# A change to a kernel

A Trainium2 kernel in raw Bass. Each change is traced through the code before it is run; then its result is given, and at the end why.

## The inputs

From the reference program:

~~~python
D_MODEL = 1024
BATCH = 1
SEQ = 256
DEPTH = 2
CTX_LEN = 256
GRID_W = 64
N_MIXERS = 3
NORM_EPS = 1e-6
F32 = jnp.float32
RW_HEAD = 64
RW_HEADS = D_MODEL // RW_HEAD
RW_DECAY_LORA = max(32, int(round(1.8 * D_MODEL ** 0.5 / 32)) * 32)
RW_AAA_LORA = max(32, int(round(1.8 * D_MODEL ** 0.5 / 32)) * 32)
RW_MV_LORA = max(32, int(round(1.3 * D_MODEL ** 0.5 / 32)) * 32)
RW_GATE_LORA = max(32, int(round(0.6 * D_MODEL ** 0.8 / 32)) * 32)
RW_LN_EPS = 64e-5
HY_ORDER = 2
HY_SHORT = 3
HY_EMB = 33
HY_BANDS = (HY_EMB - 1) // 2
HY_FILTER_HIDDEN = 64
HY_INNER_MLPS = 2
HY_FAST_DECAY = 0.3
HY_SLOW_DECAY = 1.5
HY_TARGET = 1e-2
MLA_HEADS = 16
MLA_NOPE = 64
MLA_ROPE = 32
MLA_V = 64
MLA_Q_LORA = 384
MLA_KV_LORA = 256
MLA_SCALE = (MLA_NOPE + MLA_ROPE) ** -0.5
MLA_Q_BLOCK = 128
ROPE_BASE = 10000.0
MOE_GROUPS = 4
MOE_PER_GROUP = 8
MOE_EXPERTS = MOE_GROUPS * MOE_PER_GROUP
MOE_TOPK = 2
MOE_HIDDEN = 512
MOE_ROWS = 256
~~~

The reference program's inputs, by name, type and shape:

~~~text
x: float32 [1, 256, 1024]
c: float32 [1, 1024]
ctx: float32 [1, 256, 1024]
c_ctx: float32 [1024]
ada_w: float32 [2, 1024, 6144]
ada_b: float32 [2, 6144]
norm_g: float32 [2, 2, 1024]
final_g: float32 [1024]
rw_mix: float32 [1, 6, 1024]
rw_wrkv: float32 [1, 3, 1024, 1024]
rw_wo: float32 [1, 1024, 1024]
rw_w0: float32 [1, 2, 1024]
rw_w1: float32 [1, 2, 1024, 64]
rw_w2: float32 [1, 2, 64, 1024]
rw_a0: float32 [1, 2, 1024]
rw_a1: float32 [1, 2, 1024, 64]
rw_a2: float32 [1, 2, 64, 1024]
rw_g1: float32 [1, 1024, 160]
rw_g2: float32 [1, 160, 1024]
rw_kk: float32 [1, 1024]
rw_ka: float32 [1, 1024]
rw_rk: float32 [1, 16, 64]
rw_lnw: float32 [1, 1024]
rw_lnb: float32 [1, 1024]
rw_v0: float32 [0, 1024]
rw_v1: float32 [0, 1024, 32]
rw_v2: float32 [0, 32, 1024]
hy_w_in: float32 [1, 1024, 3072]
hy_b_in: float32 [1, 3072]
hy_conv_w: float32 [1, 3, 3072]
hy_conv_b: float32 [1, 3072]
hy_f_w1: float32 [1, 33, 64]
hy_f_b1: float32 [1, 64]
hy_f_freq: float32 [1, 64]
hy_f_wi: float32 [1, 2, 64, 64]
hy_f_bi: float32 [1, 2, 64]
hy_f_w3: float32 [1, 64, 4096]
hy_skip: float32 [1, 2, 1024]
hy_w_out: float32 [1, 1024, 1024]
hy_b_out: float32 [1, 1024]
mla_w_down: float32 [0, 1024, 672]
mla_q_norm: float32 [0, 384]
mla_kv_norm: float32 [0, 256]
mla_w_uq: float32 [0, 384, 1536]
mla_w_ukv: float32 [0, 256, 2048]
mla_w_o: float32 [0, 1024, 1024]
moe_router: float32 [2, 1024, 36]
moe_router_b: float32 [2, 36]
moe_w_gate: float32 [2, 32, 1024, 512]
moe_w_up: float32 [2, 32, 1024, 512]
moe_w_down: float32 [2, 32, 512, 1024]
~~~

## The kernel

This version passes the check below. Parts that the changes do not touch are left out, as marked.

~~~python
import math
from contextlib import ExitStack
import numpy as np
import concourse.bass as bass
from concourse import mybir
F32 = mybir.dt.float32
I32 = mybir.dt.int32
U32 = mybir.dt.uint32
ALU = mybir.AluOpType
ACT = mybir.ActivationFunctionType
AX = mybir.AxisListType
P = 128
D = 1024
L = 256
KT = D // P
TT = L // P
NORM_EPS = 1e-6
EXPERTS, GROUPS, PER_GROUP, HIDDEN = 32, 4, 8, 512
# ... lines 19 to 21 left out
PAIRS = EXPERTS // 2
def constants():
# ... lines 24 to 44 left out
    at, cols = {}, 0
    for name, m in parts.items():
        at[name] = cols
        cols += m.shape[1]
    return at, np.concatenate([np.asarray(m, np.float32) for m in parts.values()], 1)
CONST_AT, CONST_ARRAY = constants()
N_CONST = CONST_ARRAY.shape[1]
class Shared:
    def __init__(self, nc, ctx, arena_cols):
        self.nc, self.ctx = nc, ctx
        self.const = ctx.enter_context(nc.sbuf_tensor("const", [P, N_CONST], F32))
        self.x_res = ctx.enter_context(nc.sbuf_tensor("x_res", [P, TT, D], F32))[:, :, :]
        self.cond = ctx.enter_context(nc.sbuf_tensor("cond", [P, KT], F32))[:, :]
        self.arena = ctx.enter_context(nc.sbuf_tensor("arena", [P, arena_cols], F32))
        self.banks = ctx.enter_context(nc.psum_tensor("banks", [P, 8, 512], F32))
        self.psum = [self.banks[:, b] for b in range(8)]
        self.cols = arena_cols
        self.at = 0
# ... lines 63 to 65 left out
    def sem(self, name):
        self.sems.append(self.nc.alloc_semaphore(name=name))
        return self.sems[-1]
# ... lines 69 to 72 left out
    def take(self, *shape):
        n = int(np.prod(shape))
        assert self.at + n <= self.cols, (self.at, n, self.cols)
        v = self.arena[:, self.at:self.at + n]
        self.at += n
        names = " ".join(f"a{i}" for i in range(len(shape)))
        if len(shape) > 1:
            v = v.rearrange(f"p ({names}) -> p {names}", **{f"a{i}": s for i, s in enumerate(shape)})
        return v
FIRST = 2 * D
# ... lines 83 to 85 left out
        self.s, self.ins, self.mods = s, ins, mods
# ... lines 87 to 91 left out
        self.bias_in, self.sum_done, self.row_ready, self.row_out = (s.sem(n) for n in ("ada_b_in", "ada_sum", "ada_row", "ada_row_out"))
# ... lines 93 to 133 left out
class LaterModulation:
    PIECES = 3
    HALF = KT // 2
    def __init__(self, s, ins, mods):
        self.s, self.ins, self.mods = s, ins, mods
# ... lines 139 to 141 left out
        self.w_in, self.bias_in, self.row_out = (s.sem(n) for n in ("later_w_in", "later_b_in", "later_out"))
# ... lines 143 to 148 left out
    def load(self, sp, m, k, open_done, open_dve):
        ada = self.ins["ada_w"].rearrange("l (p t) n -> l p t n", t=KT)
        piece, half = divmod(k, 2)
        layer, cols = self.place(m, piece)
        if m or k:
            before = (m, f"h{k - 1}") if k else (m - 1, "h5")
            sp.wait_ge(open_done, OPEN.done(*before))
            if half == 0:
                sp.wait_ge(open_dve, OPEN.taken(*before)[1])
        if half == 0:
            sp.dma_start(self.bias[0:1, 0:self.width(piece)], self.ins["ada_b"][layer, cols].unsqueeze(0)).then_inc(self.bias_in, 16)
        for g in range(self.HALF):
            sp.dma_start(self.w[g][:, 0:self.width(piece)], ada[layer, :, half * self.HALF + g, cols]).then_inc(self.w_in, 16)
    def products(self, pe, m, k, bank):
        piece, half = divmod(k, 2)
        pe.wait_ge(self.w_in, 16 * self.HALF * (2 * self.PIECES * m + k + 1))
# ... lines 165 to 173 left out
HEAD = 64
RW_LN_EPS = 64e-5
# ... lines 176 to 181 stand in the diff
        self.xk, self.xv = s.take(KT, TOK), s.take(KT, TOK)
        self.xr = s.take(KT, L)
        self.wl, self.al = s.take(TOK), s.take(TOK)
        self.gl = s.take(2, L)
        self.oT = s.take(CH, L)
        self.chv = s.take(9, CH)
# ... lines 188 to 194 stand in the diff
    nc = s.nc
    s.at = r.after
    hT = s.take(KT * 2, L + 2)
    xx = s.take(KT * 2, L)
    xw, xa = s.take(KT, TOK), s.take(KT, TOK)
# ... lines 200 to 210 left out
    first = FirstModulation(s, ins, mods, s.arena[:, 0:6 * FIRST])
    tok_in, vec_in, rows_in, w_in = s.sem("tok_in"), s.sem("vec_in"), s.sem("chrow_in"), s.sem("lora_in")
    sq_done, var_done, root_done, xn_ready = s.sem("sq_done"), s.sem("var_done"), s.sem("root1"), s.sem("xn_ready")
    scale_ready, xnT_done, hT_ready = s.sem("scale_ready"), s.sem("xnT_done"), s.sem("hT_ready")
# ... lines 215 to 232 left out
    with nc.Block(name="rwkv_inputs", no_gpsimd_drain=True) as block:
        @block.sync
        def _(sp):
            first.load_conditions(sp)
            sp.dma_start(ctxn, ins["ctx"].rearrange("b (i p) d -> p (b i) d", p=P)).then_inc(tok_in, 16)
            sp.dma_start(s.x_res, ins["x"].rearrange("b (i p) d -> p (b i) d", p=P)).then_inc(tok_in, 16)
            sp.dma_start(ng, ins["norm_g"][0, 0].rearrange("(p t) -> p t", t=KT)).then_inc(vec_in, 16)
            sp.dma_start(mix, ins["rw_mix"][0].rearrange("n (p t) -> p n t", t=KT)).then_inc(vec_in, 16)
            vecs = [ins["rw_w0"][0, 0], ins["rw_w0"][0, 1], ins["rw_a0"][0, 0], ins["rw_a0"][0, 1], ins["rw_kk"][0],
                    ins["rw_ka"][0], ins["rw_lnw"][0], ins["rw_lnb"][0], ins["rw_rk"][0].rearrange("h k -> (h k)")]
            for n, v in enumerate(vecs):
                sp.dma_start(rows[n * CH:(n + 1) * CH, :], v.rearrange("(m p) -> m p", p=P)).then_inc(rows_in, 16)
            first.load_weights(sp)
            for z in range(2):
                sp.dma_start(w1[:, :, z], ins["rw_w1"][0, z].rearrange("(p t) r -> p t r", t=KT)).then_inc(w_in, 16)
                sp.dma_start(a1[:, :, z], ins["rw_a1"][0, z].rearrange("(p t) r -> p t r", t=KT)).then_inc(w_in, 16)
            sp.dma_start(g1, ins["rw_g1"][0].rearrange("(p t) r -> p t r", t=KT)).then_inc(w_in, 16)
            first.wait_stored(sp)
            for i in range(2):
                sp.dma_start(sc[:, i], mods[0, 1 - i, D:2 * D].rearrange("(p t) -> p t", t=KT)).then_inc(vec_in, 16)
                sp.dma_start(sh[:, i], mods[0, 1 - i, 0:D].rearrange("(p t) -> p t", t=KT)).then_inc(vec_in, 16)
        @block.scalar
        def _(act):
            first.sigmoid(act)
            act.wait_ge(tok_in, 32)
            for n, (src, i) in enumerate(tiles):
                act.activation(junk, src[:, i], ACT.Square, accum_out=stat[:, n:n + 1])
                act.drain()
            act.sem_inc(sq_done, 1)
            act.wait_ge(var_done, 1)
            act.activation(stat, stat, ACT.Sqrt).then_inc(root_done, 1)
            first.store(act)
            act.wait_ge(scale_ready, 1)
            for k, t in enumerate(turn_order):
                act.wait_ge(xnT_done, k + 1)
                for i in range(2):
                    act.activation(hT[:, t * 2 + i, 1:L + 1], s.psum[t][:, i * L:(i + 1) * L], ACT.Identity,
                                   bias=sh[:, i, t:t + 1], scale=sc[:, i, t:t + 1]).then_inc(hT_ready, 1)
            act.wait_ge(lora_done, 1)
            act.activation(r.wl, s.psum[0][:, :], ACT.Tanh)
            act.wait_ge(lora_done, 2)
            act.activation(r.al, s.psum[1][:, :], ACT.Copy)
            act.wait_ge(lora_done, 3)
            act.activation(r.gl[:, 0], s.psum[2][:, 0:L], ACT.Sigmoid)
            act.activation(r.gl[0:RW_GATE - P, 1], s.psum[2][0:RW_GATE - P, L:2 * L], ACT.Sigmoid)
        @block.tensor
        def _(pe):
# ... lines 280 to 292 left out
            pe.wait_ge(hT_ready, 2 * KT)
# ... lines 294 to 305 left out
        def _(dve):
# ... lines 307 to 324 left out
            dve.wait_ge(hT_ready, 2 * KT)
# ... lines 326 to 334 left out
        def _(pool):
            pool.wait_ge(xx_ready, 1)
            to = lambda t: r.xv[:, t].rearrange("p (i c) -> p i c", i=2)
            for t in range(KT):
                pool.tensor_scalar(to(t), xx[:, t * 2:t * 2 + 2], mix[:, which["v"], t:t + 1], None, ALU.mult)
            pool.drain()
# ... lines 341 to 349 stand in the diff
def open_order():
    order = []
# ... lines 352 to 385 left out
class BankUses:
    def __init__(self, order, first_bank, banks, by_vector):
        self.place = {use: i for i, use in enumerate(order)}
        self.first_bank, self.banks = first_bank, banks
# ... lines 390 to 393 left out
    def done(self, m, name):
        return self.place[m, name] + 1
    def taken(self, m, name):
        i = self.place[m, name]
        return self.kind[i], self.nth[i]
    def before(self, m, name):
        i = self.place[m, name] - self.banks
# ... lines 401 to 409 stand in the diff
    ka1 = s.take(CH)
# ... lines 411 to 419 stand in the diff
    cum = [s.take(TOK) for _ in range(2)]
    mid, end = [s.take(STEPS) for _ in range(2)], [s.take(STEPS) for _ in range(2)]
    fargs = s.take(2, STEPS)
    fade = [s.take(2, STEPS) for _ in range(2)]
    V2, Bt, Kt = s.take(STEPS, P), s.take(STEPS, P), s.take(STEPS, P)
# ... lines 425 to 427 left out
    x_flat = s.x_res.rearrange("p a b -> p (a b)")
    Z1, Z2, S1b, S2b = (x_flat[:, n * 512:(n + 1) * 512] for n in range(4))
    S1, S2 = s.take(2, BLK, C), s.take(2, BLK, C)
    X = s.take(2, BLK, C)
    N16, R16 = s.take(272), s.take(272)
# ... lines 433 to 446 stand in the diff
             "h_ready", "g_done", "gs_ready", "u_done", "us_ready", "hy_done", "y_done", "y_ready",
             "y_var", "y_root", "yn_ready", "o_done")
    (kr_in, v_in, ka_ready, open_done, open_act, open_dve, inv_done, inv_act, inv_dve,
     sq_ready, dec_ready, ex_ready, av_read, bsum_ready, bon_ready, feat_ready, mask_ready,
     m_ready, sel_ready, turned_in, base_ready, spread_ready, turned_out, start_ready,
     h_ready, g_done, gs_ready, u_done, us_ready, hy_done, y_done, y_ready,
     yvar, yroot, yn_ready, o_done) = (s.sem(n) for n in names)
    open_taken, inv_taken = {"act": open_act, "dve": open_dve}, {"act": inv_act, "dve": inv_dve}
    def rows(n):
        return slice(n * C, (n + 1) * C)
    def flat(v):
        return v.rearrange("p a b -> p (a b)")
# ... lines 459 to 470 left out
        at = j * C if j < HALF else L + (j - HALF) * 2 * C
        return AR[par][z][:, at:at + C]
    def r_of(par, z, j):
        at = L + (j - HALF) * 2 * C + C
        return AR[par][z][:, at:at + C]
    def ar_of(par, z, j):
        at = L + (j - HALF) * 2 * C
# ... lines 478 to 493 left out
    with nc.Block(name="rwkv_heads", no_gpsimd_drain=True) as block:
        @block.sync
        def _(sp):
# ... lines 497 to 513 left out
            for m in ROUNDS[:-1]:
                n = m + 1
                if 0 <= m < CH:
                    later.load(sp, m, 0, open_done, open_dve)
                for slot in range(SLOTS):
                    if slot == 2 and 0 <= n and n + 1 < CH:
                        sp.wait_ge(open_done, OPEN.done(n, "a1"))
                        load_first(n + 1)
                    if slot == 13 and 0 <= n and n + 1 < CH:
                        sp.wait_ge(open_done, OPEN.done(n, "v"))
# ... lines 524 to 539 stand in the diff
                pool.wait_ge(mask_ready, 2 * n + half + 1)
                if (n, half) != (0, 0):
                    pool.wait_ge(inv_done, INVERSE.done(*((n, "z2c") if half else (n - 1, "z2l"))))
# ... lines 543 to 547 left out
            def keys(n):
                pool.wait_ge(ka_ready, 1)
                pool.wait_ge(open_act, OPEN.taken(n, "a1")[1])
                if n:
                    pool.wait_ge(open_done, OPEN.done(n - 1, "kl"))
# ... lines 553 to 555 left out
                pool.wait_ge(open_act, OPEN.taken(n, "k")[1])
# ... lines 557 to 559 left out
                if n >= 3:
                    pool.wait_ge(open_done, OPEN.done(n - 3, "rows"))
# ... lines 562 to 565 left out
                pool.wait_ge(open_act, OPEN.taken(n, "rg")[1])
# ... lines 567 to 576 left out
        def _(pe):
# ... lines 578 to 603 left out
            def gate(n):
# ... lines 605 to 711 left out
            def level_two_z(n, half):
                pe.wait_ge(inv_act, INVERSE.taken(n, "s1" + "cl"[half])[1])
                level(n, "z2" + "cl"[half], lambda z, b: M2[:, b], lambda z, b: s1b[:, b])
            def level_two(n, half):
                pe.wait_ge(inv_act, INVERSE.taken(n, "s2" + "cl"[half])[1])
                pe.wait_ge(inv_dve, INVERSE.taken(n, "z2" + "cl"[half])[1])
                level(n, "x" + "cl"[half], lambda z, b: (z2, s2b)[z][:, b], lambda z, b: (s2b, z2)[z][:, b])
            def chain_state(m, j):
                par = m % 2
                pe.wait_ge(h_ready, STEPS * m + j + 1)
# ... lines 722 to 729 left out
            def chain_solve(m, j):
                if j == 0:
                    pe.wait_ge(inv_act, INVERSE.taken(m, "xc")[1])
                    pe.wait_ge(open_act, OPEN.taken(m, "kc")[1])
                if j == HALF:
                    pe.wait_ge(inv_act, INVERSE.taken(m, "xl")[1])
                    pe.wait_ge(open_act, OPEN.taken(m, "kl")[1])
                    pe.wait_ge(open_act, OPEN.taken(m, "vl")[1])
                pe.wait_ge(gs_ready, STEPS * m + j + 1)
# ... lines 739 to 748 left out
            def chain_close(m, j):
                pe.wait_ge(us_ready, STEPS * m + j + 1)
                if j < STEPS - 1:
                    for z in range(2):
                        for h in range(2):
                            o = slice(h * C, (h + 1) * C)
                            mm = pe.matmul(s.psum[5 + z][rows(h), 2 * C:3 * C], Bt[rows(z), j, o], U[rows(z), o], start=False, stop=True)
                    mm.then_inc(hy_done, 1)
                if j >= HALF:
                    for h in range(2):
                        for z in range(2):
# ... lines 760 to 765 stand in the diff
                chain, now, early, behind = 0 <= m < CH, 0 <= n < CH, q < CH, m >= 1
                for slot in range(SLOTS):
                    j, phase = divmod(slot, 3)
# ... lines 769 to 836 left out
                    if early and slot == 23:
                        project(q, "rg", (6, 7))
                        gate(q)
                    if now and slot == 23:
# ... lines 841 to 846 stand in the diff
                act.wait_ge(open_done, OPEN.done(n, name))
                return s.psum[OPEN.bank(n, name)]
            def read_inverse(n, name):
                act.wait_ge(inv_done, INVERSE.done(n, name))
                return s.psum[INVERSE.bank(n, name)]
            def turn(n, name, dst, half):
                if n:
                    act.wait_ge(hy_done, (STEPS - 1) * (n - 1) + (STEPS - 1 if half else HALF))
                act.activation(flat(dst[:, half * HALF:(half + 1) * HALF]), read(n, name)[:, :], ACT.Copy).then_inc(open_act, 1)
# ... lines 856 to 862 left out
            def keys(n):
                bank = read(n, "k")
                act.activation(kk, bank[:, :], ACT.Square, scale=vec(4, n)).then_inc(sq_ready, 1)
                act.activation(kT, bank[:, :], ACT.Copy).then_inc(open_act, 1)
            def norm(n):
                act.activation(kk, read(n, "norm")[:, :], ACT.Sqrt).then_inc(open_act, 1)
            def receptance(n):
                bank = read(n, "rg")
                if n >= 3:
                    act.wait_ge(o_done, n - 2)
# ... lines 873 to 875 left out
                act.activation(rT, bank[:, 0:L], ACT.Copy).then_inc(open_act, 1)
# ... lines 877 to 888 left out
            def values(n):
                bank = read(n, "v")
                if n >= 2:
                    act.wait_ge(o_done, n - 1)
                for z in range(2):
                    act.activation(steps(VV, z), chunks(bank[:, :]), ACT.Copy)
                act.activation(vL[n % 2], bank[:, L:TOK], ACT.Copy).then_inc(open_act, 1)
# ... lines 896 to 943 left out
            def total(m, piece):
# ... lines 945 to 950 left out
                layer, cols = later.place(m, piece)
# ... lines 952 to 1020 left out
        def _(dve):
# ... lines 1022 to 1027 left out
            def decay_centre(n, z):
# ... lines 1029 to 1037 left out
                last = STEPS - 1
# ... lines 1039 to 1121 left out
            def base_small(n):
# ... lines 1123 to 1125 left out
                first, low, second = corner(R16, 2)
# ... lines 1127 to 1129 left out
                tmp = part[:, 0:8].rearrange("p (q i) -> p q i", q=4)
# ... lines 1131 to 1139 left out
            def base_level(size, tmp):
                first, low, second = corner(R16, size)
# ... lines 1142 to 1249 left out
            for m in ROUNDS:
                n, q = m + 1, m + 2
                chain, now, early, behind = 0 <= m < CH, 0 <= n < CH, q < CH, m >= 1
                for slot in range(SLOTS):
# ... lines 1254 to 1319 left out
                        modulate(m, 5)
                    if now and slot == 22:
# ... lines 1322 to 1361 stand in the diff
        places = ((2, 0), (0, 2))[layer]
        self.wg = []
        for block in places:
            s.at = block * KT * HIDDEN * 2
            self.wg.append([s.take(KT, HIDDEN) for _ in range(2)])
        s.at = 3 * KT * HIDDEN * 2
# ... lines 1368 to 1375 left out
        sem = lambda n: s.nc.alloc_semaphore(name=f"{layer}_{n}")
# ... lines 1377 to 1379 left out
        self.vec_in, self.router_in, self.gate_in = sem("vec_in"), sem("router_in"), sem("gate_in")
    def mod_row(self, mods, k):
        return mods[self.layer, 0, k * D:(k + 1) * D]
    def load_rows(self, sp, ins, mods):
        by_tile = lambda v: v.rearrange("(p t) -> p t", t=KT)
        sp.dma_start(self.sc, by_tile(self.mod_row(mods, 4))).then_inc(self.vec_in, 16)
        sp.dma_start(self.sh, by_tile(self.mod_row(mods, 3))).then_inc(self.vec_in, 16)
        sp.dma_start(self.ng, by_tile(ins["norm_g"][self.layer, 1])).then_inc(self.vec_in, 16)
        sp.dma_start(self.router, ins["moe_router"][self.layer].rearrange("(p t) n -> p t n", t=KT)).then_inc(self.router_in, 16)
        sp.dma_start(self.router_b, ins["moe_router_b"][self.layer].partition_broadcast(P)).then_inc(self.router_in, 16)
    def load(self, sp, ins, kind, e, j, par=0):
        src, tiles, dst, sem = {"gate": ("moe_w_gate", KT, self.wg[par][j], self.wg_in[par][j]),
# ... lines 1392 to 1395 left out
    def load_pair(self, sp, ins, kind, first=0, par=0):
        for j in range(2):
            self.load(sp, ins, kind, first + j, j, par)
def expert_layer(s, experts, ins, mods, hyena=None):
# ... lines 1400 to 1403 left out
    s.at = experts.large
# ... lines 1405 to 1407 left out
    xT = s.take(KT, P)
# ... lines 1409 to 1411 left out
    assert s.at <= 2 * experts.large
    s.at = experts.small
    xT1 = acc[:, 0].rearrange("p (k q) -> p k q", k=KT)
    shift_wide = y.rearrange("p (k q) -> p k q", k=KT)
    router_s = s.take(KT, GROUPS + EXPERTS)
    const_b = s.take(GROUPS + EXPERTS)
# ... lines 1418 to 1424 stand in the diff
    logit = s.take(TT, GROUPS + EXPERTS)
    glog = s.take(TT, 8)
# ... lines 1427 to 1430 left out
    tmp = s.take(TT, EXPERTS)
# ... lines 1432 to 1443 left out
    G, U, X0, X1 = s.psum[0:4]
    OUT = s.psum[4:8]
# ... lines 1446 to 1448 left out
    vec_in, router_in, gate_in = experts.vec_in, experts.router_in, experts.gate_in
    squares_done, var_done, root_done = s.sem(q + "squares"), s.sem(q + "var"), s.sem(q + "root")
    scale_ready, shift_ready, router_ready = s.sem(q + "scale"), s.sem(q + "shift"), s.sem(q + "router")
    turned, turned_dve, turned_act = s.sem(q + "turned"), s.sem(q + "turned_dve"), s.sem(q + "turned_act")
    const_done, logits_done = s.sem(q + "const"), s.sem(q + "logits")
# ... lines 1454 to 1458 left out
    gate_done, up_done, down_done = s.sem(q + "gate"), s.sem(q + "up"), s.sem(q + "down")
    silu_ready, h_ready, hT_done, hT_ready = s.sem(q + "silu"), s.sem(q + "h"), s.sem(q + "hTd"), s.sem(q + "hT")
    y_ready, scat_done = s.sem(q + "y"), s.sem(q + "scat")
    out_read, gated, added = s.sem(q + "out_read"), s.sem(q + "gated"), s.sem(q + "added")
    def flat(v):
        return v.rearrange("p a b -> p (a b)")
    with nc.Block(name=f"experts{experts.layer}", no_gpsimd_drain=True) as block:
        @block.sync
        def _(sp):
            def after(i, par):
# ... lines 1469 to 1475 left out
            sp.dma_start(gate_b, experts.mod_row(mods, 5).partition_broadcast(P)).then_inc(gate_in, 16)
# ... lines 1477 to 1489 left out
            with sp.Fori(0, EXTRA // 2) as m:
                with sp.If(n_extra > m * 2):
                    sp.wait_ge(scat_done, m * 4 + 4 * PAIRS)
                    for j in range(2):
                        e = sp.value_load(extra_i[0:1, bass.ds(m * 2 + j, 1)], min_val=0, max_val=EXPERTS - 1)
                        experts.load(sp, ins, "gate", e, j, 1)
                        experts.load(sp, ins, "up", e, j)
                        experts.load(sp, ins, "down", e, j)
        def gather(pe, i, par):
            pe.wait_ge(sel_ready, i + 1)
            if isinstance(i, int) and i == 0:
                pe.wait_ge(hx_ready, TT)
            for k in range(KT):
                for t in range(TT):
                    mm = pe.matmul((X0, X1)[k // 4][:, k % 4 * P:(k % 4 + 1) * P], hx[:, t, k * P:(k + 1) * P],
                                   sel[par][:, t].rearrange("p a b -> p (a b)"), start=(t == 0), stop=(t == TT - 1))
            mm.then_inc(gath_done, 1)
# ... lines 1507 to 1531 left out
        def down_product(pe, i, last=False):
            pe.wait_ge(hT_ready, i + 1)
            if not last:
# ... lines 1535 to 1538 left out
            for half, bank in enumerate((X0, X1)):
                for t in range(HK):
                    for j in range(2):
# ... lines 1542 to 1551 stand in the diff
            NL = GROUPS + EXPERTS
            for t, banks in enumerate(((X0, X1), (OUT[0], OUT[1]))):
# ... lines 1554 to 1570 stand in the diff
                mm = pe.matmul(G[:, EXPERTS:2 * EXPERTS], s.c("ones" if t == 0 else "before"), member[:, t],
                               start=(t == 0), stop=(t == TT - 1))
            for t in range(TT):
                mm = pe.matmul(G[:, 2 * EXPERTS:3 * EXPERTS], s.c("ones"), member[:, t],
                               start=(t == 0), stop=(t == TT - 1))
            mm.then_inc(rank_done, 1)
# ... lines 1577 to 1588 stand in the diff
            with pe.Fori(0, PAIRS // 2 - 2) as n:
                pair(n * 2 + 2, 0, n + 2)
# ... lines 1591 to 1597 stand in the diff
                with pe.If(n_extra > m * 2):
                    i = m + PAIRS
                    gather(pe, i, 0)
                    gate_product(pe, i, 1, m + (PAIRS // 2 + 1))
                    up_product(pe, i)
# ... lines 1603 to 1609 stand in the diff
        def turned_rows(eng, tiles, i):
            eng.wait_ge(gath_done, i + 1)
            for k in tiles:
                src = (X0, X1)[k // 4][:, k % 4 * P:(k % 4 + 1) * P]
                if k < 4:
                    op = eng.tensor_scalar(xT[:, k], src, sc[:, k:k + 1], sh[:, k:k + 1], ALU.mult, ALU.add)
# ... lines 1616 to 1625 stand in the diff
            act.activation(y[:, 512:D], X1[:, :], ACT.Copy).then_inc(y_ready, 1)
        @block.scalar
        def _(act):
            for t in range(TT):
                act.activation(acc[:, 1, :], s.x_res[:, t], ACT.Square, accum_out=small[:, t, 0:1])
# ... lines 1631 to 1637 left out
            op.then_inc(turned_act, 1)
            act.wait_ge(rstd_ready, 1)
            for t in range(TT):
                act.activation(hx[:, t].rearrange("p (k q) -> p q k", k=KT), s.x_res[:, t].rearrange("p (q k) -> p q k", k=KT),
# ... lines 1642 to 1644 left out
                act.activation(glog[:, t, 4:8], glog[:, t, 0:4], ACT.Exp, bias=small[:, t, 3:4],
                               accum_out=small[:, t, 4:5])
            act.activation(small[:, :, 6:7], small[:, :, 5:6], ACT.Exp)
# ... lines 1648 to 1660 stand in the diff
            with act.Fori(0, EXTRA // 2) as m:
                with act.If(n_extra > m * 2):
# ... lines 1663 to 1669 stand in the diff
            at = slot_of[:, :, two].unsqueeze(3).to_broadcast([P, TT, 2, CAP])
            wt = weight_of[:, :, two].unsqueeze(3).to_broadcast([P, TT, 2, CAP])
            io = iota[:, 0:CAP].unsqueeze(1).unsqueeze(1).to_broadcast([P, TT, 2, CAP])
# ... lines 1673 to 1675 left out
        def hidden_rows(dve, i):
            dve.wait_ge(silu_ready, i + 1)
            dve.wait_ge(up_done, i + 1)
            dve.tensor_tensor(h, U[:, :], sg, ALU.mult).then_inc(h_ready, 1)
# ... lines 1680 to 1682 left out
        def _(dve):
# ... lines 1684 to 1689 left out
            dve.wait_ge(router_in, 32)
            NL = GROUPS + EXPERTS
            dve.tensor_tensor(router_s, router, sc.unsqueeze(2).to_broadcast([P, KT, NL]), ALU.mult).then_inc(router_ready, 1)
# ... lines 1693 to 1696 left out
            dve.tensor_copy(xT[:, 4:8].rearrange("p a b -> p (a b)"), X1[:, :]).then_inc(turned_dve, 1)
# ... lines 1698 to 1704 left out
            for t in range(TT):
                dve.wait_ge(logits_done, t + 1)
# ... lines 1707 to 1799 left out
            def pair(i, par, last=False):
                if not (isinstance(i, int) and i == 0):
                    dve.wait_ge(hT_done, i)
                if not last:
                    select_slots(dve, i + 1, 1 - par)
                if isinstance(i, int) and i == 0:
                    find_extras()
                    take_extras(range(0, 2))
                if isinstance(i, int) and i == 1:
                    take_extras(range(6, EXTRA))
                    count_extras()
                hidden_rows(dve, i)
                if not last:
                    copy_turned(dve, i + 1)
# ... lines 1814 to 1845 left out
        def _(pool):
            for k in range(4):
                c = slice(k % 2 * 512, (k % 2 + 1) * 512)
                pool.wait_ge(gated, k + 1)
                pool.tensor_tensor(s.x_res[:, k // 2, c], s.x_res[:, k // 2, c], acc[:, k // 2, c], ALU.add)
            pool.drain()
            pool.sem_inc(added, 1)
# ... lines 1853 to 1874 left out
class HyenaTensors:
    SLOTS = 2
    def __init__(self, s, experts):
        self.ring = s.arena[:, experts.large * 2:experts.large * 3].rearrange("p (b t n) -> p b t n", b=2, t=KT)
        s.at = experts.large * 5 + TT * D + 2 * 2 * D
# ... lines 1880 to 1885 left out
        s.at = self.constants - 2 * P
        self.rows, self.rows2 = s.take(P), s.take(P)
        sem = lambda n: s.nc.alloc_semaphore(name="hy_" + n)
# ... lines 1889 to 1908 left out
def hyena_layer(s, hy, experts, ins, mods):
    nc = s.nc
    BLK = HY_BLK
    SLOTS = hy.SLOTS
# ... lines 1913 to 1923 left out
    s.at = 0
    window = s.take(TT, D)
    hT = s.take(KT, L)
    up = [s.take(L + 2) for _ in range(2)]
# ... lines 1928 to 1933 left out
    s.at = experts.large
    u = s.take(BLK, L)
    tmp = s.take(2, D)
    assert s.at <= 2 * experts.large
    s.at = 3 * experts.large
# ... lines 1939 to 1945 left out
    gate, b_out = tmp[:, 0], tmp[:, 1]
    w_out = hy.ring.rearrange("p b t n -> p (b t n)").rearrange("p (m n) -> p m n", m=CH)
    half_a, half_b = (f_w3[:, k * D:(k + 1) * D].rearrange("p (f n) -> p f n", f=2) for k in range(2))
    S = lambda n: s.sem("hy_" + n)
# ... lines 1950 to 1956 left out
    sq_done, var_done, root_done, xn_ready, xnT_done, hT_ready, scale_ready = (S(n) for n in
# ... lines 1958 to 1961 left out
    with nc.Block(name="hyena_inputs", no_gpsimd_drain=True) as block:
        @block.sync
        def _(sp):
            for i in range(TT):
                sp.dma_start(window[:, i], ins["hy_deltas"].partition_broadcast(P)).then_inc(win_in, 16)
            sp.wait_ge(chv_done, 1)
            sp.dma_start(f_w3[0:FH, :], ins["hy_f_w3"][0]).then_inc(f3_in, 16)
            for b in range(SLOTS, BLK // 4):
                sp.wait_ge(in_done, 4 * (b - SLOTS) + 4)
                hy.load_ring(sp, ins, b)
# ... lines 1972 to 2174 left out
    vT_done, vt_ready, dft_done, vhat_ready, real_ready, imag_ready, y_done, y_ready = (S(n) for n in
        ("vT_done", "vt_ready", "dft_done", "vhat_ready", "real_ready", "imag_ready", "y_done", "y_ready"))
    o_done = S("o_done")
    with nc.Block(name="hyena_convolutions", no_gpsimd_drain=True) as block:
        @block.sync
        def _(sp):
            src = ins["hy_w_out"][0].rearrange("(m p) n -> p m n", p=P)
            for h in range(2):
                sp.dma_start(w_out[:, 4 * h:4 * h + 4], src[:, 4 * h:4 * h + 4]).then_inc(wout_in[h], 16)
            sp.dma_start(gate, mods[1, 0, 2 * D:3 * D].partition_broadcast(P)).then_inc(row_in, 16)
            sp.dma_start(b_out, ins["hy_b_out"][0].partition_broadcast(P)).then_inc(row_in, 16)
            experts.load_pair(sp, ins, "gate")
            sp.wait_ge(y_done, 8)
            experts.load_rows(sp, ins, mods)
            experts.load_pair(sp, ins, "up")
            experts.load_pair(sp, ins, "down")
# ... lines 2191 to 2233 left out
        def _(act):
            for od in range(2):
                for half in range(2):
                    c = slice(half * 512, (half + 1) * 512)
                    for i in range(TT):
                        act.wait_ge(vT_done, od * 4 + half * 2 + i + 1)
                        act.activation(vt[:, i, c], s.psum[half * 2 + i][:, :], ACT.Copy).then_inc(vt_ready, 1)
                    for n in range(4):
                        part, ft = n // 2, n % 2
                        act.wait_ge(dft_done, (od * 2 + half) * 4 + n + 1)
                        act.activation(vhat[:, part, ft, c], s.psum[4 + n][:, :], ACT.Copy).then_inc(vhat_ready, 1)
        @block.gpsimd
        def _(pool):
            for od in range(2):
                for half in range(2):
                    c = slice(half * 512, (half + 1) * 512)
                    pool.wait_ge(vhat_ready, (od * 2 + half) * 4 + 4)
                    pool.tensor_tensor(prod[:, 1, :, c], vhat[:, 0, :, c], khat[:, od, 1, :, c], ALU.mult)
                    pool.tensor_tensor(half_b, vhat[:, 1, :, c], khat[:, od, 0, :, c], ALU.mult)
                    pool.drain()
                    pool.tensor_tensor(prod[:, 1, :, c], prod[:, 1, :, c], half_b, ALU.add).then_inc(imag_ready, 1)
                    pool.drain()
# ... lines 2256 to 2286 left out
def final_norm(s, ins, out):
    nc = s.nc
    s.at = 0
# ... lines 2290 to 2293 left out
    g_in, sq_done, var_done, root_done, y_ready, y_out = (s.sem("fin_" + n) for n in ("g", "sq", "var", "root", "y", "out"))
    with nc.Block(name="final_norm", no_gpsimd_drain=True) as block:
        @block.sync
        def _(sp):
            sp.dma_start(g, ins["final_g"].partition_broadcast(P)).then_inc(g_in, 16)
            dst = out[0].rearrange("(i p) d -> i p d", p=P)
            for i in range(TT):
                sp.wait_ge(y_ready, i + 1)
                sp.dma_start(dst[i], y[:, i]).then_inc(y_out, 16)
            sp.wait_ge(y_out, 16 * TT)
        @block.scalar
        def _(act):
            for i in range(TT):
                act.activation(junk, s.x_res[:, i], ACT.Square, accum_out=stat[:, i:i + 1])
                act.drain()
            act.sem_inc(sq_done, 1)
            act.wait_ge(var_done, 1)
            act.activation(stat, stat, ACT.Sqrt).then_inc(root_done, 1)
        @block.vector
        def _(dve):
            dve.wait_ge(sq_done, 1)
            dve.tensor_scalar(stat, stat, 1.0 / D, NORM_EPS, ALU.mult, ALU.add).then_inc(var_done, 1)
            dve.wait_ge(root_done, 1)
            dve.reciprocal(stat, stat)
            dve.wait_ge(g_in, 16)
            dve.drain()
            for i in range(TT):
                dve.scalar_tensor_tensor(y[:, i], s.x_res[:, i], stat[:, i:i + 1], g, ALU.mult, ALU.mult).then_inc(y_ready, 1)
def load_constants(s, ins):
    nc = s.nc
    const_in = s.sem("const_in")
    with nc.Block(name="constants", no_gpsimd_drain=True) as block:
        @block.sync
        def _(sp):
            sp.dma_start(s.const[:, :], ins["const"]).then_inc(const_in, 16)
            sp.wait_ge(const_in, 16)
# ... lines 2330 to 2336 left out
def build(nc, ins, out):
    mods = nc.dram_tensor("mods", (2, 2, 6 * D), F32, kind="Internal").ap()
    with ExitStack() as ctx:
# ... lines 2340 to 2350 stand in the diff
        expert_layer(s, experts[1], ins, mods)
        final_norm(s, ins, out)
# ... lines 2353 to 2358 left out
    ins = {n[3:]: nc.dram_tensor(n, a.shape, F32, kind="ExternalInput").ap() for n, a in arrays.items()}
# ... lines 2360 to 2363 left out
~~~

## The check

Each version is built for the chip and then run in the instruction-level simulator with its race detector on. The run must end, and the outputs must be finite and agree with the reference within bounds. A version can fail by a data race, a semaphore race, a deadlock, NaN or inf, wrong values, a read of memory that it has not written, or a refusal by the build. The simulator fills memory that was never written with NaN and refuses most reads of bytes that still belong to an earlier tile.

## Change 1, to the kernel above

~~~diff
--- before.py
+++ after.py
@@ -176,6 +176,9 @@
 TOK = 2 * L
 CH = D // P
 HALF_DECAY = math.exp(-0.5)
+C = 64
+STEPS = TOK // C
+HALF = STEPS // 2
 class RwkvTensors:
     def __init__(self, s):
         s.at = 0
@@ -188,7 +191,15 @@
         self.after = s.at
         self.wo = s.arena[:, 0:CH * D].rearrange("p (m n) -> p m n", m=CH)
         self.x = s.arena[:, CH * D:(CH + TT) * D].rearrange("p (i n) -> p i n", i=TT)
-        self.gate = s.arena[:, self.after:self.after + D]
+        self.bon = [s.take(L) for _ in range(3)]
+        self.heads = s.at
+        self.gate = s.arena[:, self.heads:self.heads + D]
+        self.tmp = [s.arena[:, (CH + TT) * D + k * 512:(CH + TT) * D + (k + 1) * 512] for k in range(2)]
+        s.at = s.cols - (2 * L + 3 * L + HALF * P + TT * P + 8 + TOK)
+        self.vL = [s.take(L) for _ in range(2)]
+        self.gT = [s.take(L) for _ in range(3)]
+        self.Y, self.yc, self.st, self.outT = s.take(HALF, P), s.take(TT, P), s.take(8), s.take(TOK)
+        self.until = s.cols - (2 * L + 3 * L + HALF * P + TT * P + 8 + TOK)
         self.wo_in = [s.sem(f"wo_in{h}") for h in range(4)]
         self.x_in, self.gate_in = s.sem("x_again_in"), s.sem("gate1_in")
 def rwkv_inputs(s, r, ins, mods):
@@ -341,9 +352,6 @@
             for t in range(KT):
                 pool.tensor_tensor(to(t), to(t), hT[:, t * 2:t * 2 + 2, 1:L + 1], ALU.add)
             pool.drain()
-C = 64
-STEPS = TOK // C
-HALF = STEPS // 2
 SLOTS = 3 * STEPS
 BLK = HALF * 2
 STEP_OF_CHUNK = [[0, 1, 2, 3, 4, 5, 6, 7], [3, 2, 1, 0, 7, 6, 5, 4]]
@@ -401,9 +409,9 @@
         return (self.kind[i], self.nth[i]) if i >= 0 else (None, 0)
 OPEN = BankUses(open_order(), 0, 2, lambda name: name == "ys" or name[0] == "h")
 INVERSE = BankUses(inverse_order(), 2, 3, lambda name: name[0] in "zp")
-def rwkv_heads(s, r, ins, mods):
+def rwkv_heads(s, r, experts, ins, mods):
     nc = s.nc
-    s.at = r.after
+    s.at = r.heads
     wkv = [s.take(KT, P) for _ in range(3)]
     w2, a2 = s.take(P), s.take(P)
     g2 = s.take(2, P)
@@ -411,9 +419,7 @@
     kT, kk = s.take(TOK), s.take(TOK)
     rT = s.take(L)
     VV = s.take(STEPS, 2, C)
-    vL = [s.take(L) for _ in range(2)]
-    gT = [s.take(L) for _ in range(3)]
-    bon = [s.take(L) for _ in range(3)]
+    vL, gT, bon = r.vL, r.gT, r.bon
     AR = [[s.take(3 * L) for _ in range(2)] for _ in range(2)]
     BB, KK = s.take(STEPS, 2, C), s.take(STEPS, 2, C)
     sg = [s.take(TOK) for _ in range(2)]
@@ -433,14 +439,14 @@
     prod, part = s.take(64), s.take(64)
     WYc, WYl = s.take(HALF, 2, C), s.take(HALF, 2, 2 * C)
     G, U, H, Hf = s.take(2, 2 * C), s.take(P), s.take(2, C), s.take(2, C)
-    Y = s.take(HALF, P)
-    yc = s.take(TT, P)
-    st = s.take(8)
-    outT = s.take(TOK)
+    Y, yc, st, outT = r.Y, r.yc, r.st, r.outT
     ysq = outT[:, 0:L].rearrange("p (a b) -> p a b", a=TT)
     T_in, T_out, W1, W2 = Z1, Z2, S1b, S2b
     wide = S1b
     later = LaterModulation(s, ins, mods)
+    assert s.at <= r.until
+    OUT_BANKS = (2, 3, 4, 5)
+    out_done = s.sem("wo_done")
     names = ("rw_kr_in", "rw_v_in", "ka_ready", "open_done", "open_act", "open_dve", "inv_done", "inv_act", "inv_dve",
              "sq_ready", "dec_ready", "ex_ready", "av_read", "bsum_ready", "bon_ready", "feat_ready", "mask_ready",
              "m_ready", "sel_ready", "turned_in", "base_ready", "spread_ready", "turned_out", "start_ready",
@@ -524,16 +530,24 @@
                         load_values(n + 1)
                     if 0 <= m < CH and slot in (4, 8, 12, 15, 19):
                         later.load(sp, m, (4, 8, 12, 15, 19).index(slot) + 1, open_done, open_dve)
-                    if m == CH - 1 and slot in (2, 6, 10, 14):
-                        h = (2, 6, 10, 14).index(slot)
+                    if m == CH - 2 and slot in (2, 6, 14, 18):
+                        h = (2, 6, 14, 18).index(slot)
                         if h == 0:
+                            sp.wait_ge(open_done, OPEN.done(CH - 1, "k"))
+                        if h == 2:
                             sp.wait_ge(open_done, OPEN.done(CH - 1, "v"))
                         sp.dma_start(r.wo[:, 2 * h:2 * h + 2], wo_rows[:, 2 * h:2 * h + 2]).then_inc(r.wo_in[h], 16)
-                    if m == CH - 1 and slot == 17:
+                    if m == CH - 1 and slot == 2:
                         sp.dma_start(r.x, ins["x"].rearrange("b (i p) d -> p (b i) d", p=P)).then_inc(r.x_in, 16)
-                    if m == CH - 1 and slot == 18:
+                    if m == CH - 1 and slot == 6:
                         sp.wait_ge(later.row_out, 16 * (later.PIECES + 1))
                         sp.dma_start(r.gate, mods[0, 0, 2 * D:3 * D].partition_broadcast(P)).then_inc(r.gate_in, 16)
+            sp.wait_ge(y_ready, HALF * CH)
+            sp.wait_ge(later.row_out, 16 * later.PIECES * CH)
+            experts.load_rows(sp, ins, mods)
+            experts.load_pair(sp, ins, "gate")
+            experts.load_pair(sp, ins, "up")
+            experts.load_pair(sp, ins, "down")
         @block.gpsimd
         def _(pool):
             def level_masks(n, half):
@@ -760,6 +774,19 @@
                             o = slice(h * C, (h + 1) * C)
                             mm = pe.matmul(s.psum[7][rows(z), P + h * C:P + (h + 1) * C], RB[m % 2][rows(z), h, j - HALF], U[rows(z), o], start=True, stop=True)
                     mm.then_inc(y_done, 1)
+            def project_out(m, k):
+                if k == 0:
+                    pe.wait_ge(o_done, m + 1)
+                    pe.wait_ge(r.wo_in[m // 2], 16)
+                if m == 0 and k == 0:
+                    pe.wait_ge(inv_act, INVERSE.taken(CH - 1, "xl")[1])
+                    pe.wait_ge(inv_dve, INVERSE.taken(CH - 1, "z2l")[1])
+                i, h = divmod(k, 2)
+                mm = pe.matmul(s.psum[OUT_BANKS[k]][:, :], r.oT[:, m, i * P:(i + 1) * P], r.wo[:, m, h * 512:(h + 1) * 512],
+                               start=(m == 0), stop=(m == CH - 1))
+                if m == CH - 1:
+                    mm.then_inc(out_done, 1)
+            out_work = [(m, k) for m in range(CH - 1) for k in range(3)]
             pe.wait_ge(ka_ready, 1)
             for m in ROUNDS:
                 n, q = m + 1, m + 2
@@ -841,6 +868,15 @@
                         level_two(n, 0)
                     if chain and slot == 23:
                         total(m, 2)
+                    if m == CH - 1 and slot >= 9:
+                        first, last = ((slot - 9 + k) * len(out_work) // (SLOTS - 9) for k in range(2))
+                        for block_, k in out_work[first:last]:
+                            project_out(block_, k)
+                    if m == CH and slot == 2:
+                        for block_ in range(CH - 1):
+                            project_out(block_, 3)
+            for k in range(4):
+                project_out(CH - 1, k)
         @block.scalar
         def _(act):
             def read(n, name):
@@ -1322,40 +1358,15 @@
                         level_z(n, "z2c", Z2)
                     if early and slot == 23:
                         unit_keys(q)
-def rwkv_output(s, r, experts, ins, mods):
-    nc = s.nc
-    o_done = s.sem("wo_done")
-    tmp = [s.arena[:, (CH + TT) * D + k * 512:(CH + TT) * D + (k + 1) * 512] for k in range(2)]
-    with nc.Block(name="rwkv_output", no_gpsimd_drain=True) as block:
-        @block.sync
-        def _(sp):
-            experts.load_rows(sp, ins, mods)
-            experts.load_pair(sp, ins, "gate")
-            experts.load_pair(sp, ins, "up")
-            experts.load_pair(sp, ins, "down")
-        @block.tensor
-        def _(pe):
-            for m in range(CH):
-                if m % 2 == 0:
-                    pe.wait_ge(r.wo_in[m // 2], 16)
-                for i in range(TT):
-                    for h in range(2):
-                        mm = pe.matmul(s.psum[i * 2 + h][:, :], r.oT[:, m, i * P:(i + 1) * P], r.wo[:, m, h * 512:(h + 1) * 512],
-                                       start=(m == 0), stop=(m == CH - 1))
-                        if m == CH - 1:
-                            mm.then_inc(o_done, 1)
-        @block.vector
-        def _(dve):
             dve.wait_ge(r.gate_in, 16)
             dve.wait_ge(r.x_in, 16)
-            for i in range(TT):
-                for h in range(2):
-                    k = i * 2 + h
-                    c = slice(h * 512, (h + 1) * 512)
-                    dve.wait_ge(o_done, k + 1)
-                    dve.tensor_tensor(tmp[k % 2], s.psum[k][:, :], r.gate[:, c], ALU.mult)
-                    dve.drain()
-                    dve.tensor_tensor(s.x_res[:, i, c], r.x[:, i, c], tmp[k % 2], ALU.add)
+            for k in range(4):
+                i, h = divmod(k, 2)
+                c = slice(h * 512, (h + 1) * 512)
+                dve.wait_ge(out_done, k + 1)
+                dve.tensor_tensor(r.tmp[k % 2], s.psum[OUT_BANKS[k]][:, :], r.gate[:, c], ALU.mult)
+                dve.drain()
+                dve.tensor_tensor(s.x_res[:, i, c], r.x[:, i, c], r.tmp[k % 2], ALU.add)
 class ExpertTensors:
     def __init__(self, s, layer):
         self.layer = layer
@@ -1418,7 +1429,7 @@
     hT = s.take(HK, P)
     sel = [s.take(TT, 2, CAP) for _ in range(2)]
     selw = [s.take(TT, 2, CAP) for _ in range(2)]
-    selwT = s.take(TT, P)
+    selwT = [s.take(TT, P) for _ in range(2)]
     NE = EXPERTS + EXTRA
     slot_of = s.take(TT, NE)
     weight_of = s.take(TT, NE)
@@ -1542,10 +1553,10 @@
                         mm = pe.matmul(bank[j * CAP:(j + 1) * CAP, :], hT[:, t, j * CAP:(j + 1) * CAP],
                                        wd[j][:, t, half * 512:(half + 1) * 512], start=(t == 0), stop=(t == HK - 1))
             mm.then_inc(down_done, 1)
-        def scatter(pe, i, start=False, stop=False):
+        def scatter(pe, i, par, start=False, stop=False):
             pe.wait_ge(y_ready, i + 1)
             for k in range(4):
-                pe.matmul(OUT[k][:, :], selwT[:, k // 2], y[:, k % 2 * 512:(k % 2 + 1) * 512],
+                pe.matmul(OUT[k][:, :], selwT[par][:, k // 2], y[:, k % 2 * 512:(k % 2 + 1) * 512],
                           start=start, stop=stop).then_inc(scat_done, 1)
         @block.tensor
         def _(pe):
@@ -1554,17 +1565,18 @@
                 for k in range(KT):
                     mm = pe.transpose(banks[k // 4][:, k % 4 * P:(k % 4 + 1) * P], s.x_res[:, t, k::KT], s.c("ident"))
                 mm.then_inc(turned, 1)
-            pe.wait_ge(router_in, 32)
+            def logits(t, ready, x):
+                pe.wait_ge(ready, 1)
+                for k in range(KT):
+                    mm = pe.matmul((U, OUT[3])[t][:, 0:NL], x[:, k], router_s[:, k], start=(k == 0), stop=(k == KT - 1))
+                mm.then_inc(logits_done, 1)
+            pe.wait_ge(router_ready, 1)
+            logits(0, turned_dve, xT)
             pe.wait_ge(shift_ready, 1)
             for k in range(KT):
                 mm = pe.matmul(OUT[2][:, 0:NL], shift_wide[:, k], router[:, k], start=(k == 0), stop=(k == KT - 1))
             mm.then_inc(const_done, 1)
-            pe.wait_ge(router_ready, 1)
-            for t, (ready, x) in enumerate(((turned_dve, xT), (turned_act, xT1))):
-                pe.wait_ge(ready, 1)
-                for k in range(KT):
-                    mm = pe.matmul((U, OUT[3])[t][:, 0:NL], x[:, k], router_s[:, k], start=(k == 0), stop=(k == KT - 1))
-                mm.then_inc(logits_done, 1)
+            logits(1, turned_act, xT1)
             pe.wait_ge(member_ready, 1)
             pe.matmul(G[:, 0:EXPERTS], s.c("before"), member[:, 0], start=True, stop=True)
             for t in range(TT):
@@ -1577,12 +1589,12 @@
             gather(pe, 0, 0)
             def pair(i, par, uses, first=False, second=False, last=False):
                 gate_product(pe, i, par, uses)
-                if not first:
-                    scatter(pe, i - 1, start=second)
                 up_product(pe, i)
                 if not last:
                     gather(pe, i + 1, 1 - par)
                 turn_hidden(pe, i, par)
+                if not first:
+                    scatter(pe, i - 1, 1 - par, start=second)
                 down_product(pe, i, last)
             pair(0, 0, 1, first=True)
             pair(1, 1, 1, second=True)
@@ -1591,7 +1603,7 @@
                 pair(n * 2 + 3, 1, n + 2)
             pair(PAIRS - 2, 0, PAIRS // 2)
             pair(PAIRS - 1, 1, PAIRS // 2, last=True)
-            scatter(pe, PAIRS - 1, stop=True)
+            scatter(pe, PAIRS - 1, 1, stop=True)
             pe.wait_ge(extra_ready, 1)
             n_extra = pe.value_load(extra_i[0:1, EXTRA:EXTRA + 1], min_val=0, max_val=EXTRA)
             with pe.Fori(0, EXTRA // 2) as m:
@@ -1603,7 +1615,7 @@
                     turn_hidden(pe, i, 0)
                     down_product(pe, i, last=True)
                     pe.wait_ge(out_read, m * 4 + 4)
-                    scatter(pe, i, start=True, stop=True)
+                    scatter(pe, i, 0, start=True, stop=True)
         def silu_gate(act, i):
             act.wait_ge(gate_done, i + 1)
             act.activation(sg, G[:, :], ACT.Silu).then_inc(silu_ready, 1)
@@ -1616,10 +1628,10 @@
                 else:
                     op = eng.activation(xT[:, k], src, ACT.Identity, bias=sh[:, k:k + 1], scale=sc[:, k:k + 1])
             return op
-        def copy_hidden(act, i):
+        def copy_hidden(act, i, par):
             act.wait_ge(hT_done, i + 1)
-            act.activation(flat(selwT), U[:, 0:TT * P], ACT.Copy)
-            act.activation(flat(hT), G[:, :], ACT.Copy).then_inc(hT_ready, 1)
+            act.activation(flat(hT), G[:, :], ACT.Copy)
+            act.activation(flat(selwT[par]), U[:, 0:TT * P], ACT.Copy).then_inc(hT_ready, 1)
         def copy_rows(act, i):
             act.wait_ge(down_done, i + 1)
             act.activation(y[:, 0:512], X0[:, :], ACT.Copy)
@@ -1648,13 +1660,17 @@
             act.drain()
             act.sem_inc(exps_done, 1)
             turned_rows(act, range(4, KT), 0).then_inc(xT_act, 1)
-            with act.Fori(0, PAIRS - 1) as i:
+            def pair(i, par):
                 silu_gate(act, i)
                 turned_rows(act, range(4, KT), i + 1).then_inc(xT_act, 1)
-                copy_hidden(act, i)
+                copy_hidden(act, i, par)
                 copy_rows(act, i)
+            with act.Fori(0, PAIRS // 2 - 1) as n:
+                pair(n * 2, 0)
+                pair(n * 2 + 1, 1)
+            pair(PAIRS - 2, 0)
             silu_gate(act, PAIRS - 1)
-            copy_hidden(act, PAIRS - 1)
+            copy_hidden(act, PAIRS - 1, 1)
             copy_rows(act, PAIRS - 1)
             act.wait_ge(extra_ready, 1)
             n_extra = act.value_load(extra_i[0:1, EXTRA:EXTRA + 1], min_val=0, max_val=EXTRA)
@@ -1663,7 +1679,7 @@
                     i = m + PAIRS
                     turned_rows(act, range(4, KT), i).then_inc(xT_act, 1)
                     silu_gate(act, i)
-                    copy_hidden(act, i)
+                    copy_hidden(act, i, 0)
                     copy_rows(act, i)
         def select_slots(dve, i, par):
             two = slice(2 * i, 2 * i + 2) if isinstance(i, int) else bass.ds(i * 2, 2)
@@ -2340,11 +2356,10 @@
         s = Shared(nc, ctx, ARENA)
         load_constants(s, ins)
         r = RwkvTensors(s)
-        rwkv_inputs(s, r, ins, mods)
-        rwkv_heads(s, r, ins, mods)
         experts = [ExpertTensors(s, layer) for layer in range(2)]
         hyena = HyenaTensors(s, experts[0])
-        rwkv_output(s, r, experts[0], ins, mods)
+        rwkv_inputs(s, r, ins, mods)
+        rwkv_heads(s, r, experts[0], ins, mods)
         s.clear_semaphores()
         expert_layer(s, experts[0], ins, mods, hyena)
         hyena_layer(s, hyena, experts[1], ins, mods)
~~~

### Trace

1. Hunks in order.
   - C, STEPS and HALF move up.
   - RwkvTensors takes `bon`, `heads`, a moved `gate`, `tmp`, and a tail holding vL, gT, Y, yc, st, outT, with `until`.
   - rwkv_heads uses these and adds `OUT_BANKS` 2 to 5 and `out_done`.
   - The sync queue loads `wo` a round earlier, loads x and gate earlier, and loads the expert weights at its end.
   - PE gains `project_out`; DVE gains the residual add; the rwkv_output block goes.
   - `selwT` becomes two buffers and `scatter` takes `par`.
   - The logits products are reordered.
   - PE `pair` moves `scatter(i - 1)` from before `up_product` to after `turn_hidden`.
   - `copy_hidden` swaps its copies, and the Activation loop is unrolled by two.
   - build makes ExpertTensors and HyenaTensors earlier.

2. Tail space. 2L + 3L + HALF*P + TT*P + 8 + TOK = 512 + 768 + 512 + 256 + 8 + 512 = 2568. The takes are vL 512, gT 768, Y 512, yc 256, st 8, outT 512, also 2568, so the tail ends exactly at `s.cols`. The same tensors left the middle, so the new end lies 2568 columns below the old one, and `assert s.at <= r.until` holds whenever the old take fitted.

3. Does `wo` land on live data? By the printed takes xk is columns 0 to 4096 and xv 4096 to 8192. Each `wo` load covers 2048 columns, so h = 0, 1 cover xk after `OPEN.done(CH - 1, "k")`, and h = 2, 3 cover xv after `"v"`. x covers xr (8192 to 10240) in round 7; its last named use, "rg" of block 7, is projected at q = 7, round 5, slot 23. Those waits match the regions.

4. Do the expert loads overwrite something live? Layer 0 gate weights start at 2 * 8192 = 16384. `wo`, x and tmp end at 11264. The printed takes put `after` near 13896, bon to 14664, and gate 14664 to 15688, all below 16384. The sync queue waits `y_ready` HALF*CH = 32, the last Y evacuation; Y, yc, st, outT, gT and bon were moved out of the weights' way. Modulation storage is covered by `row_out` 16*3*8 = 384. The places of `sc` and `router` are in left-out lines; no overlap is visible.

5. `project_out`, first trip (0, 0) at round 7, slot 9: it waits `o_done` 1, `wo_in[0]`, and the "xl" and "z2l" evacuations before writing bank 2. Those were the last inverse uses named for Activation and Vector. Could PE wait on its own later work? Block 7's `level_two(n, 1)` must precede slot 9; its call is left out, and chain_solve needs "xl" only at j = 4, that is slots 12 to 14. Last trips: item 20 falls by slot 23 and needs `o_done` 7. No printed line shows a cycle. Bank 5 is first written at round CH, slot 2; chain_close for j = 7 waits `us_ready` for the last chain step, and its j < STEPS - 1 test stops bank-5 updates there. Counting: `out_done` reaches 4, and DVE waits 1 to 4 before reading banks 2 to 5, with a drain between product and add.

6. Removing the output block removes the barrier between the heads' work and the output's. DVE writes `x_res` after `out_done`, which needs `o_done` 8, the last head's output, so the scratch in x_res is finished on the chain that produced oT.

7. Logits. `pe.wait_ge(router_in, 32)` goes, but DVE waits `router_in` 32 before incrementing `router_ready`, which PE now waits on before reading `router` too. `turned_dve` comes after `router_ready` on DVE, so the new PE order makes no visible cycle. This closes.

8. selwT. `copy_hidden(i, par)` writes `selwT[par]`; `scatter(i, par)` reads it in pair i + 1 after `turn_hidden(i + 1)`. The next writer, i + 2, waits `hT_done` i + 3, which follows that scatter in PE order; PE matmuls start and complete in program order, as the Trainium skill states. For y: `copy_rows(i)` waits `down_done` i + 1, which follows scatter(i - 1). For U: `down_product(i - 1)` waits `hT_ready` i, now incremented on the U copy, before `up_product(i)`. These close. Activation parity: 7 trips cover 0 to 13, then 14 with 0 and 15 with 1; the same as PE.

9. X0 and X1: does anything order `gather(i + 1)` after `copy_rows(i - 1)`? `down_product(i - 1)` writes banks X0, X1; Activation then runs `act.activation(y[:, 0:512], X0[:, :], ACT.Copy)` and `act.activation(y[:, 512:D], X1[:, :], ACT.Copy).then_inc(y_ready, 1)`, reaching `y_ready` = i. In the old pair, `scatter(pe, i - 1, ...)` with `pe.wait_ge(y_ready, i)` stood before gather, so PE had seen X0 and X1 read. The new pair runs gate_product(i), up_product(i), `gather(pe, i + 1, 1 - par)`, turn_hidden, and only then scatter.

10. Run i = 1. pair(0) ends with down_product(0) into X0, X1. Activation after that does copy_rows(0): waits `down_done` 1, copies, `y_ready` = 1. PE goes on to gate_product(1), up_product(1), gather(2). The printed gather waits only `pe.wait_ge(sel_ready, i + 1)`, here 3; the hx wait is for i = 0. `sel_ready` 3 comes from DVE select_slots(2) in its pair(1), which waits `hT_done` 1, set by turn_hidden(0), before down_product(0) even starts. So sel_ready says nothing of copy_rows(0).

11. Could the xT wait of gate_product(1) cover it? Activation's pair(0) is silu_gate(0), turned_rows(1) with `xT_act`, copy_hidden(0), copy_rows(0): the xT_act increment precedes copy_rows(0). silu_gate(1) does follow copy_rows(0) on Activation, and `h_ready` follows that, but its consumer is turn_hidden(1), after gather(2). The bodies of gate_product and up_product are left out; nothing printed shows a `y_ready` wait there, and their inputs (xT, weights) do not need one. A middle trip (i = 8) and the last gather (pair 14 gathering 15) have the same gap; the extras gather after a scatter and are fine.

12. So PE writes X0 and X1 while Activation may still be reading them, with no ordering semaphore. The Trainium skill's PSUM page says TensorE writing and ScalarE reading one bank and quadrant together is a collision that the hardware does not arbitrate. Gate and up products may usually give the copies time, which does not order them for a race detector.

13. Weighing: the head overlap rests on left-out slots but closes where printed. The lost `y_ready` wait ahead of gather is met in pair 1 of the first expert layer, on every run. The forecast is a data race on banks X0 and X1, unless an unseen wait in the gate or up product covers it.

Verdict before the run: it fails with a data race (chance of passing: 17 in 100).

### Result

The version failed with a data race.

~~~text
PsumBankConflict: PSUM bank conflict (core 0): PE WRITE(banks) and the earlier Activation READ(banks) both use PSUM bank 2, partitions 0-31, and nothing orders them: the earlier instruction is Activation instruction #568 and engine PE is only synchronized with Activation instructions through #567.
Prior Instruction I-10369 : ACT Activation wait:S[0_down]>=R[Activation_tmp_10354] out=[dt.float32@arena_set+14336:[[49672, 128], [1, 512]]] in=[dt.float32@banks_set+1024:[[4096, 128], [1, 512]], 0, 1, 0] func=ActivationFunctionType.Copy 
Current Instruction I-9787 :  PE Matmult wait:S[0_sel]>=3 out=[dt.float32@banks_set+1024:[[4096, 128], [1, 128]]] in=[dt.float32@arena_set+43168:[[49672, 128], [1, 128]], dt.float32@arena_set+8192:[[49672, 128], [1, 128]]] start_tensor_calc=True stop_tensor_calc=False tile_size=(128, 128) tile_position=(0, 0) 
~~~

## Trying a fix

Steps 9 to 12 found it: `I-9787` with `S[0_sel]>=3` is gather(2) writing bank 2, X0; Activation #568, waiting on `0_down`, is copy_rows(0) reading it, and PE knows only #567. Every non-first gather needs `y_ready` i, which covers X1 too.

~~~diff
--- before.py
+++ after.py
@@ -1592,4 +1592,6 @@
                 up_product(pe, i)
                 if not last:
+                    if not first:
+                        pe.wait_ge(y_ready, i)
                     gather(pe, i + 1, 1 - par)
                 turn_hidden(pe, i, par)
~~~

The increment of `y_ready` to i sits on the X1 copy of copy_rows(i - 1), after the X0 copy, so both reads precede gather(i + 1). That copy needs only `down_done` i, already issued by PE in the previous pair, so no cycle appears. Counts stay unchanged, and scatter keeps its later place. The remaining risk is a second fault later in the expert layers or in left-out lines; the traced buffers close, so passing is likely. Chance of passing: 87 in 100.

The patched version passed the check.

The run confirms that `pe.wait_ge(y_ready, i)` cures the fault (not run on a chip). It puts `gather(i + 1)` after `copy_rows(i - 1)` again, as it was before the change; the scatter move and the two `selwT` buffers stay. "Every non-first gather needs `y_ready` i" is too wide: `gather(1)`, in `pair(0, 0, 1, first=True)`, has no earlier `copy_rows`. The extras' gathers do need the order, but already have it from the `y_ready` wait in the scatter before them. No further place needs mending.

## Why change 1 failed

The rule is on the Trainium skill's PSUM page: a TensorE write and a ScalarE read of one bank and quadrant must be ordered by a semaphore. Before the change, the `y_ready` wait inside `scatter(pe, i - 1, start=second)` stood ahead of the gather and gave that order. By the same page the chip does not arbitrate such a collision: it raises an error and the data can be wrong.

The trace in hindsight. The forecast was right, and by the real cause. Steps 9 and 10 decided it.

Step 11 rested on left-out bodies of `gate_product` and `up_product`; the message settles that doubt, since PE had seen no Activation instruction past the one before the read. Step 5 rested on left-out slots for the head overlap, and step 4 on the left-out places of `sc` and `router`. Those lines stand unchanged in the patched version, so the check found no fault there. The trace named no second fault.

To carry over. When work that starts with a semaphore wait is moved later on its engine, list every instruction that it used to precede and now follows, and check whether that wait also guarded the memory they touch and whether anything else still does. Here it guarded banks X0 and X1 for the next gather.
